# A change to a kernel

A Trainium2 kernel in Tile. Each change is traced through the code before it is run; then its result is given, and at the end why.

## The inputs

From the reference program:

~~~python
D_MODEL = 2048
BATCH = 1
SEQ = 256
DEPTH = 1
GRID_W = 64
D_MIX = D_MODEL
NH_A = 4
DH_A = D_MIX // 2 // NH_A
W_A = NH_A * DH_A
NH_B = 8
DH_B = (D_MIX - W_A) // NH_B
W_B = NH_B * DH_B
CHUNK = 64
WIN_ROWS_MAX = 8
WIN_COLS = 16
D_FF = ((8 * D_MODEL // 3 + 255) // 256) * 256
CONV_W = 3
N_MOD = 6
N_GATES = 4 * NH_A
IN_SIZES = (W_A, W_A, W_A, W_A, N_GATES, W_B, W_B, W_B)
IN_COLS = sum(IN_SIZES)
IN_SPLITS = tuple(int(s) for s in np.cumsum(IN_SIZES)[:-1])
EPS = 1e-6
DEPTH_2 = 2
N_MIXERS = 2
N_A = (DEPTH_2 + N_MIXERS - 1) // N_MIXERS
N_B = DEPTH_2 // N_MIXERS
NORM_EPS = 1e-6
SGU_BLOCK = 128
SGU_WIDTH = 2 * D_MODEL
SGU_GROUPS = 16
SGU_GROUP_DIM = SGU_WIDTH // SGU_GROUPS
MLA_HEADS = 16
Q_LORA_RANK = 448
KV_LORA_RANK = 512
QK_NOPE_DIM = 128
QK_ROPE_DIM = 64
V_HEAD_DIM = 128
MLA_WIDTH = MLA_HEADS * V_HEAD_DIM
ROPE_THETA = 10000.0
Q_BLOCK = 128
_drawn_inputs = setup_inputs
def setup_inputs(seed=0):
    out = dict(first_inputs(seed))
    for name, value in second_inputs(seed + 1).items():
        if name != "x":
            out[name + "_2"] = value
    return out
def setup_inputs(seed=0):
    import zlib
    import numpy as np
    out = dict(_drawn_inputs(seed))
    spreads = {}
    factors = {'g_norm1': 8.0,
     'g_head_a': 8.0,
     'rpb': 8.0,
     'g_norm2': 8.0,
     'conv_b': 8.0,
     'ada_b_2': 3.246,
     'post_g_2': 2.752,
     'sgu_norm_g_2': 6.012,
     'sgu_b_s_2': 5.077,
     'mla_q_norm_g_2': 8.0,
     'mla_kv_norm_g_2': 3.817}
    for name, (base, spread) in spreads.items():
        noise = np.random.default_rng([zlib.crc32(name.encode()), seed]).standard_normal(out[name].shape)
        drawn = base * np.exp(spread * noise) if base else spread * noise
        out[name] = __import__('jax').numpy.asarray(drawn.astype(out[name].dtype))
    for name, factor in factors.items():
        out[name] = (out[name] * factor).astype(out[name].dtype)
    return out
~~~

## The kernel

This version passes the check below. Parts that the changes do not touch are left out, as marked.

~~~python
from contextlib import ExitStack
import numpy as np
import concourse.bass as bass
import concourse.tile as tile
from concourse import mybir
from concourse._compat import with_exitstack
F32 = mybir.dt.float32
F32R = mybir.dt.float32r
AF = mybir.ActivationFunctionType
ALU = mybir.AluOpType
AX = mybir.AxisListType
PSUM = bass.MemoryType.PSUM
P = 128
S = 256
NB = 2
D = 2048
KD = D // P
DFF = 5632
KF = DFF // P
NCOL = 1024
KSUB = 2
PAIR = 2
EPS = 1e-6
EXP_SET = "natural_log_exp_and_others"
C_ID, C_UP, C_LO, C_WIN, C_COS, C_SIN, C_REV, C_ALL = 0, 128, 256, 384, 448, 512, 576, 704
def constants():
    c = np.zeros((P, C_ALL), np.float32)
    r = np.arange(P)
    c[:, C_ID:C_ID + P] = np.eye(P)
# ... lines 30 to 35 left out
    c[:, C_WIN:C_WIN + 64] = np.tile(np.where(inside, 0.0, 1e30), (2, 1))
# ... lines 37 to 43 left out
def net(ctx: ExitStack, tc: tile.TileContext, I, out: bass.AP, until=None):
    nc = tc.nc
    V, A, G, T, SY = nc.vector, nc.scalar, nc.gpsimd, nc.tensor, nc.sync
    def pool(name, bufs=1, stack=ctx, **kw):
        return stack.enter_context(tc.tile_pool(name=name, bufs=bufs, **kw))
    keep = pool("keep")
    wp = pool("wp")
    sm = pool("sm")
    ps = pool("ps", space=PSUM)
    def mm_bank():
        return ps.tile([P, 512], F32, tag="mm", name="mm", bufs=6)
    def ms_bank():
        return ps.tile([P, 512], F32, tag="ms", name="ms", bufs=2)
    def small(n, tag, bufs=4):
        return sm.tile([P, n], F32, tag=tag, name=tag, bufs=bufs)
    st_pool = [None]
    def stage8():
        return st_pool[0].tile([P, NB, NCOL], F32, tag="b8", name="b8", bufs=1)
    def scratch_hT():
        return keep.tile([P, 4, D], F32, tag="hT", name="scr")
    def w512(tag="w512", bufs=4):
        return sm.tile([P, 512], F32, tag=tag, name=tag, bufs=bufs)
    A.preload_act_table_set(EXP_SET)
    cst = keep.tile([P, C_ALL], F32, name="cst")
    vecT = keep.tile([P, 352 + 32], F32, name="vecT")
    x = keep.tile([P, NB, D], F32, name="x")
    ones = keep.tile([P, P], F32, name="ones")
    mhalf = keep.tile([P, 8], F32, name="mhalf")
    adaT = keep.tile([P, 12, KD], F32, name="adaT")
    cond = keep.tile([P, 2 * KD], F32, name="cond")
    mods = keep.tile([P, 5, KD], F32, name="mods")
    ident = cst[:, C_ID:C_ID + P]
    flip = cst[:, C_REV:C_REV + P]
    ones_r = keep.tile([P, P], F32R, name="ones_r")
    V.memset(ones, 1.0)
    V.tensor_copy(ones_r, ones)
    V.memset(mhalf, -0.5)
    rows = sm.tile([P, 4, P], F32, tag="w512", name="rows", bufs=4)
    G.memset(rows, 0.0)
    SY.dma_start(out=rows[0:16, 3, :], in_=I["c"].rearrange("o (k p) -> (o k) p", p=P))
    SY.dma_start(out=rows[16:32, 3, :], in_=I["c_2"].rearrange("o (k p) -> (o k) p", p=P))
    SY.dma_start(out=cst, in_=I["cst"])
    def fm(name, row0, blk, n, width=P, src=None):
        src = I[name] if src is None else src
        A.dma_start(out=rows[row0:row0 + n, blk, 0:width], in_=src)
    def load_vectors():
        flat = lambda n, p=P: I[n].rearrange("o (k p) -> (o k) p", p=p)
        fm("g_norm1", 0, 0, 16, src=flat("g_norm1"))
        fm("g_norm2", 16, 0, 16, src=flat("g_norm2"))
        fm("pre_g_2", 32, 0, 32, src=flat("pre_g_2"))
        fm("g_head_a", 64, 0, 8, src=flat("g_head_a"))
        fm("kv", 72, 0, 4, src=flat("mla_kv_norm_g_2"))
        fm("qn", 76, 0, 4, width=112, src=flat("mla_q_norm_g_2", 112))
        fm("bs", 80, 0, 16, src=I["sgu_b_s_2"][0])
        fm("gf", 96, 0, 16, src=I["g_final"].rearrange("(k p) -> k p", p=P))
        cw = I["conv_w"][0].rearrange("j (k p) -> (j k) p", p=P)
        fm("cw", 0, 1, 128, src=cw[0:128])
        fm("cw", 0, 2, 4, src=cw[128:132])
        fm("cb", 4, 2, 44, src=flat("conv_b"))
        fm("pg", 48, 2, 32, src=flat("post_g_2"))
        fm("ng", 80, 2, 32, src=flat("sgu_norm_g_2"))
    def transpose_vectors():
        pt = ms_bank()
        for b in range(3):
            n = (112, 128, 112)[b]
            T.transpose(pt[:, 112 * b + (16 if b == 2 else 0):][:, :n], rows[0:n, b, :], ident[0:n, 0:n])
        V.tensor_copy(vecT[:, 0:352], pt[:, 0:352])
    def vec(r0, n, blk=0):
        base = (0, 112, 240)[blk] + r0
        return vecT[:, base:base + n]
    load_vectors()
    pc = ms_bank()
    T.transpose(pc[:, 0:32], rows[0:32, 3, :], ident[0:32, 0:32])
    cT = small(32, "s32")
    V.tensor_copy(cT, pc[:, 0:32])
    e32 = small(32, "s32")
    A.activation(e32, cT, AF.Exp, scale=-1.0)
    V.tensor_scalar(out=e32, in0=e32, scalar1=1.0, scalar2=None, op0=ALU.add)
    V.reciprocal(e32, e32)
    V.tensor_mul(cond, cT, e32)
    def raw_tile():
        return wp.tile([P, KSUB * NCOL], F32, tag="raw", name="raw", bufs=4)
    ada_sets = [("w_ada", "b_ada", 0, j, 0) for j in range(6)] + [
        ("ada_w_2", "ada_b_2", l, j, 16) for l in range(2) for j in range(3)]
    def ada_unit(si, c0, width, new_raw):
        wn, bn, l, j, k0 = ada_sets[si]
        n0 = j * D + c0
        acc = wp.tile([P, NCOL], F32, tag="acc", name="acc", bufs=2)[:, 0:width]
        G.memset(acc, 0.0)
        SY.dma_start(out=acc[0:1, :], in_=I[bn][l:l + 1, n0:n0 + width])
        kpp = KSUB * NCOL // width
        for kp in range(KD // kpp):
            raw = new_raw().rearrange("p (k n) -> p k n", k=kpp)
            SY.dma_start(out=raw, in_=I[wn][l, kp * kpp * P:(kp + 1) * kpp * P, n0:n0 + width]
                         .rearrange("(k p) n -> p k n", p=P))
            for k in range(kpp):
                kb = kp * kpp + k
                V.scalar_tensor_tensor(out=acc, in0=raw[:, k, :], scalar=cond[:, k0 + kb:k0 + kb + 1], in1=acc,
                                       op0=ALU.mult, op1=ALU.add)
            if kp == KD // kpp - 1:
                pf = ms_bank()
                nb = width // P
                for b in range(nb):
                    T.matmul(pf[:, b:b + 1], lhsT=acc[:, b * P:(b + 1) * P], rhs=ones[:, 0:1], start=True, stop=True)
                V.tensor_copy(adaT[:, si, c0 // P:c0 // P + nb], pf[:, 0:nb])
            yield
    def ada_gen():
        for si in range(2, len(ada_sets)):
            for half in range(2):
                yield from ada_unit(si, half * NCOL, NCOL, raw_tile)
    ada = ada_gen()
    ada_state = {"done": 0, "credit": 0.0, "rate": 0.0, "head": None}
    def ada_step():
        try:
            next(ada)
            ada_state["done"] += 1
        except StopIteration:
            ada_state["rate"] = 0.0
    def ada_until(nsets):
        while ada_state["done"] < (nsets - 2) * 16:
            ada_step()
    def tick(amount):
        if ada_state["head"]:
            return ada_state["head"](amount)
        ada_state["credit"] += amount * ada_state["rate"]
        while ada_state["credit"] >= 1.0:
            ada_state["credit"] -= 1.0
            ada_step()
    def per_load(nn):
        return 4 if nn <= 512 else 2
    def products(ready, banks, nb, nk):
        for b in range(NB):
            bs = slice(b * P, (b + 1) * P)
            for k, pr, hi, lo, xh, xl in ready:
                for w, a, st, sp in ((hi, xh, k == 0, False), (lo, xh, False, False), (hi, xl, False, k == nk - 1)):
                    for c, bank in enumerate(banks[b]):
                        T.matmul(bank[:, 0:nb], lhsT=a[0:pr, bs], rhs=w[:, c * nb:(c + 1) * nb], start=st, stop=sp)
    def stream(W, ks, supers, lhs, evac, pre=None):
        gi = 0
        for groups in supers:
            banks = [[[mm_bank() for _ in range(nn // nb)] for _ in range(NB)] for _, nn, nb in groups]
            step = max(per_load(nn) for _, nn, _ in groups)
            for i0 in range(0, len(ks), step):
                if pre is not None:
                    pre(i0)
                for g, (n0, nn, nb) in enumerate(groups):
                    kpp = per_load(nn)
                    units, ready = 0, []
                    for i in range(i0, min(i0 + step, len(ks)), kpp):
                        m = min(kpp, len(ks) - i)
                        r0, pr = ks[i]
                        raw = raw_tile()
                        rv = raw[0:pr, 0:m * nn].rearrange("p (k n) -> p k n", k=m)
                        SY.dma_start(out=rv, in_=W[r0:r0 + m * pr, n0:n0 + nn].rearrange("(k p) n -> p k n", p=pr))
                        u = max(1, kpp // KSUB)
                        for k0 in range(0, m, u):
                            ku = min(u, m - k0)
                            hi = wp.tile([P, NCOL], F32R, tag="hi", name="hi", bufs=3)
                            lo = wp.tile([P, NCOL], F32R, tag="lo", name="lo", bufs=3)
                            src = raw[0:pr, k0 * nn:(k0 + ku) * nn]
                            A.copy(hi[0:pr, 0:ku * nn], src)
                            V.tensor_tensor(out=lo[0:pr, 0:ku * nn], in0=src, in1=hi[0:pr, 0:ku * nn].bitcast(F32),
                                            op=ALU.subtract)
                            for k in range(ku):
                                xh, xl = lhs(i + k0 + k, gi + g)
                                ready.append((i + k0 + k, pr, hi[0:pr, k * nn:(k + 1) * nn],
                                              lo[0:pr, k * nn:(k + 1) * nn], xh, xl))
                            units += 1
                            if units == PAIR or i + k0 + ku == min(i0 + step, len(ks)):
                                products(ready, banks[g], nb, len(ks))
                                units, ready = 0, []
                        tick(m * nn / (KSUB * NCOL))
            for g, (n0, nn, nb) in enumerate(groups):
                evac(gi, n0, banks[g])
                gi += 1
    def kblocks(rows_, p=P):
        return [(i * p, p) for i in range(rows_ // p)]
    def cgroups(c0, n, width=NCOL, nb=512):
        return [[(c0 + i * width, width, nb)] for i in range(n // width)]
    def cgroups_tail(c0, n):
        return cgroups(c0, n - NCOL) + cgroups(c0 + n - NCOL, NCOL, 512)
    def split_lhs(spool, srcT, order=None):
        have = {}
        def get(i, gi):
            if i % 2 == 0:
                kb = order[i] if order else i
                n = min(2, srcT.shape[1] - kb)
                h = spool.tile([P, 2, S], F32R, tag="sh", name="sh", bufs=3)
                l = spool.tile([P, 2, S], F32R, tag="sl", name="sl", bufs=3)
                A.copy(h[:, 0:n], srcT[:, kb:kb + n, :])
                V.tensor_tensor(out=l[:, 0:n], in0=srcT[:, kb:kb + n, :], in1=h[:, 0:n].bitcast(F32), op=ALU.subtract)
                have[0] = (h, l)
            h, l = have[0]
            return h[:, i % 2, :], l[:, i % 2, :]
        return get
    def row_bc(cols, dst):
        n = cols.shape[1]
        ch = sm.tile([P, 2, n], F32R, tag="ch", name="ch", bufs=2)
        V.tensor_copy(ch[:, 0], cols)
        V.tensor_tensor(out=ch[:, 1], in0=cols, in1=ch[:, 0].bitcast(F32), op=ALU.subtract)
        for c in range(0, n, 4):
            pt = ms_bank()
            for part in range(2):
                dg = sm.tile([P, 512], F32R, tag="w512", name="dg", bufs=4)
                V.tensor_tensor(out=dg.rearrange("p (a b) -> p a b", a=4),
                                in0=ident.unsqueeze(1).to_broadcast([P, 4, P]),
                                in1=ch[:, part, c:c + 4].bitcast(F32).unsqueeze(2).to_broadcast([P, 4, P]), op=ALU.mult)
                T.matmul(pt, lhsT=ones_r, rhs=dg, start=part == 0, stop=part == 1)
            A.copy(dst[:, c * P:(c + 4) * P], pt)
    def row_load(src, n0, n, dst):
        SY.dma_start(out=dst, in_=bass.AP(tensor=src.tensor, offset=n0, ap=[[0, P], [1, n]]))
    def rsqrt_mean(dst, sums, n, width):
        V.tensor_scalar(out=dst, in0=sums, scalar1=1.0 / n, scalar2=EPS, op0=ALU.mult, op1=ALU.add)
        G.tensor_tensor(out=dst, in0=dst, in1=mhalf[:, 0:width], op=ALU.pow)
    def ssq_acc(src, acc):
        j = w512("junk", 1)
        A.activation(j[:, 0:src.shape[-1]], src, AF.Square, accum_out=acc)
    def fold(parts):
        s = small(2, "s2")
        V.tensor_reduce(out=s, in_=parts, axis=AX.X, op=ALU.add)
        return s
    def to_hT(r, a, b, hh, hl, chunks=range(4), busy=False):
        for c in chunks:
            xs = sm.tile([P, NB, 512], F32, tag="xs", name="xs", bufs=2)
            for t in range(NB):
                V.tensor_scalar(out=xs[:, t], in0=x[:, t, c * 512:(c + 1) * 512], scalar1=r[:, t:t + 1], scalar2=None,
                                op0=ALU.mult)
            for k2 in range(2):
                pt = ms_bank()
                for k in range(2):
                    for t in range(NB):
                        T.transpose(pt[:, k * S + t * P:][:, :P], xs[:, t, (2 * k2 + k) * P:][:, :P], ident)
                kb = 4 * c + 2 * k2
                ht = w512()
                for k in range(2):
                    A.activation(ht[:, k * S:(k + 1) * S], pt[:, k * S:(k + 1) * S], AF.Identity,
                                 scale=a[:, kb + k:kb + k + 1], bias=b[:, kb + k:kb + k + 1])
                h3 = ht.rearrange("p (k s) -> p k s", k=2)
                (A.copy if busy else V.tensor_copy)(hh[:, kb:kb + 2, :], h3)
                V.tensor_tensor(out=hl[:, kb:kb + 2, :], in0=h3, in1=hh[:, kb:kb + 2, :].bitcast(F32), op=ALU.subtract)
    def new_hT():
        h = keep.tile([P, 2, KD, S], F32R, tag="hT", name="hT")
        return h[:, 0], h[:, 1]
    def scale_plus_one(dst, sc, g):
        V.scalar_tensor_tensor(out=dst, in0=sc, scalar=1.0, in1=g, op0=ALU.add, op1=ALU.mult)
    def evac_tm(banks, dst, nb=512, scale=None):
        for t in range(NB):
            for c, bk in enumerate(banks[t]):
                d = dst[:, t, c * nb:(c + 1) * nb]
                if scale is not None:
                    A.mul(d, bk[:, 0:nb], scale)
                elif c % 2:
                    V.tensor_copy(d, bk[:, 0:nb])
                else:
                    A.copy(d, bk[:, 0:nb])
    def transpose_pair(src, col, width=P, perm=None):
        pt = ms_bank()
        for k in range(2):
            for t in range(NB):
                T.transpose(pt[0:width, k * S + t * P:][:, :P], src[:, t, col + k * width:][:, :width], perm or ident)
        return pt
    def finish(t):
        with ExitStack():
            for b in range(NB):
                SY.dma_start(out=out[0, b * P:(b + 1) * P, :], in_=t[:, b, :])
    s0 = ctx.enter_context(ExitStack())
    head = pool("head", stack=s0)
    def head_raw():
        return head.tile([P, KSUB * NCOL], F32, tag="raw", name="raw", bufs=5)
    hh, hl = new_hT()
    r1 = small(2, "r1", 1)
    def load_x():
        for t in range(NB):
            SY.dma_start(out=x[:, t, :], in_=I["x"][0, t * P:(t + 1) * P, :])
        transpose_vectors()
        parts = small(8, "ssq")
        for t in range(NB):
            for c in range(4):
                ssq_acc(x[:, t, c * 512:(c + 1) * 512], parts[:, t * 4 + c:t * 4 + c + 1])
        rsqrt_mean(r1, fold(parts.rearrange("p (t c) -> p t c", t=NB)), D, 2)
    def head_gen():
        for q in range(4):
            for si in (1, 0):
                for _ in ada_unit(si, q * 512, 512, head_raw):
                    yield
            qs = slice(4 * q, 4 * q + 4)
            scale_plus_one(mods[:, 0, qs], adaT[:, 1, qs], vec(0, 16)[:, qs])
            to_hT(r1, mods[:, 0], adaT[:, 0], hh, hl, [q], busy=True)
            if q == 3:
                s0.close()
            yield
    head_steps = head_gen()
    head_state = {"n": 0, "credit": 0.0}
    def head_to(n):
        while head_state["n"] < n:
            next(head_steps)
            head_state["n"] += 1
    def head_part(i0):
        if i0 == 0:
            head_to(5)
            load_x()
        head_to(9 * (i0 // 4 + 1))
    def head_tick(amount):
        head_state["credit"] += 3.0 * amount
        n = min(int(head_state["credit"]), 36 - head_state["n"])
        head_state["credit"] -= n
        head_to(head_state["n"] + n)
    W = I["w_in"][0]
    s1 = ctx.enter_context(ExitStack())
    s2 = ExitStack()
    env = {}
    def open_stage_one():
        env["cat"] = pool("cat", stack=s1, reuse_waits="tile").tile([P, KD, S], F32, name="catT")
        env["f8"] = st_pool[0] = pool("f8", stack=s1.enter_context(s2), reuse_waits="tile")
    def fm_tile(name):
        if name not in env:
            env[name] = env["f8"].tile([P, 8, S], F32, tag="f8", name=name, bufs=4)
        return env[name]
    def tm_tile(name):
        return env["f8"].tile([P, NB, NCOL], F32, tag="f8", name=name, bufs=4)
    def lhs_h(i, gi):
        return hh[:, i, :], hl[:, i, :]
    def evac_fm(name, first=0, scale=None, perm=None):
        def go(gi, n0, banks):
            dstT = fm_tile(name)
            st = stage8()
            evac_tm(banks, st, scale=scale)
            for k in range(0, 4 * len(banks[0]), 2):
                pt = transpose_pair(st, k * P, perm=perm)
                (A.copy if k % 4 else V.tensor_copy)(dstT[:, first + k:first + k + 2, :].rearrange("p k s -> p (k s)"), pt)
        return go
    QB = dict(scale=-P ** -0.5, perm=flip)
    def evac_first(gi, n0, banks):
        if gi == 0:
            open_stage_one()
            evac_fm("kbT")(gi, n0, banks)
        else:
            evac_fm("qbT", 4, **QB)(gi, n0, banks)
    ada_state["head"] = head_tick
    stream(W, kblocks(D), [[(5136, NCOL, 512), (4624, 512, 512)]], lhs_h, evac_first, pre=head_part)
    ada_state.update(rate=0.81, head=None)
    bg = keep.tile([P, 16], F32, name="bg")
    gt = keep.tile([P, NB, 4, 4], F32, name="gt")
    SY.dma_start(out=bg, in_=bass.AP(tensor=I["b_gates"].tensor, offset=0, ap=[[0, P], [1, 16]]))
    def evac_gates(gi, n0, banks):
        for t in range(NB):
            V.tensor_tensor(out=gt[:, t].rearrange("p a b -> p (a b)"), in0=banks[t][0][:, 0:16], in1=bg, op=ALU.add)
        st = stage8()
        for t in range(NB):
            A.mul(st[:, t, 0:248], banks[t][0][:, 16:264], QB["scale"])
            A.mul(st[:, t, 248:512], banks[t][1][:, 0:264], QB["scale"])
        for k in range(0, 4, 2):
            pt = transpose_pair(st, k * P, perm=flip)
            (A.copy if k % 4 else V.tensor_copy)(fm_tile("qbT")[:, k:k + 2, :].rearrange("p k s -> p (k s)"), pt)
    stream(W, kblocks(D), [[(4096, 528, 264)]], lhs_h, evac_gates)
    kbT, qbT, catT = env["kbT"], env["qbT"], env["cat"]
    def gate_prep():
# ... lines 401 to 403 left out
        lf = keep.tile([P, 16], F32, name="lf")
        bc = keep.tile([P, 16], F32, name="bc")
        gs = keep.tile([P, 16], F32, name="gs")
        em = keep.tile([P, 16], F32, name="em")
        a = small(16, "s16")
        V.scalar_tensor_tensor(out=sh(a), in0=f, scalar=-1.0, in1=f, op0=ALU.mult, op1=ALU.max)
        A.activation(a, a, AF.Exp, scale=-1.0)
        A.activation(a, a, AF.Ln, bias=1.0)
        V.scalar_tensor_tensor(out=sh(lf), in0=f, scalar=0.0, in1=sh(a), op0=ALU.min, op1=ALU.subtract)
        up, lo = cst[:, C_UP:C_UP + P], cst[:, C_LO:C_LO + P]
# ... lines 414 to 422 left out
        V.tensor_tensor(out=sh(gs), in0=li, in1=sh(bc), op=ALU.subtract)
        pr = ms_bank()
# ... lines 425 to 427 left out
        ncm = keep.tile([4, 2, S], F32, name="ncm")
        pt = ms_bank()
        for d in range(2):
            cur = sm.tile([4, 2 * S], F32, tag="w512", name="scan", bufs=4)
# ... lines 432 to 435 left out
            while k < S:
                nxt = sm.tile([4, 2 * S], F32, tag="w512", name="scan", bufs=4)
# ... lines 438 to 445 left out
        V.tensor_tensor(out=em, in0=bc, in1=pt[:, 0:16], op=ALU.add)
        A.activation(em, em, AF.Exp, scale=-1.0)
        sel = keep.tile([4, 4, P], F32, name="sel")
# ... lines 449 to 454 left out
    for h in range(8):
        bt = sm.tile([P, 6, 64], F32, tag="w512", name="bt", bufs=4)
# ... lines 457 to 460 left out
        V.tensor_tensor(out=bt, in0=cst[:, C_WIN:C_WIN + 64].unsqueeze(1).to_broadcast([P, 6, 64]), in1=bt,
                        op=ALU.subtract)
# ... lines 463 to 494 left out
    hs = keep.tile([P, 4, NB], F32, name="hs")
    rh = keep.tile([P, 4, NB], F32, name="rh")
    for h in range(4):
        nbc = ms_bank()
        for d in range(2):
            T.matmul(nbc[:, d * S:(d + 1) * S], lhsT=sel[:, h, :], rhs=ncm[:, d, :], start=True, stop=True)
        sT = ms_bank()
        for s in range(NB):
            for k in range(2):
                T.matmul(sT[:, s * S:(s + 1) * S], lhsT=kaT[:, 2 * h + k, s * P:(s + 1) * P], rhs=qaT[:, 2 * h + k, :],
                         start=k == 0, stop=k == 1)
        pm = {}
        for d in range(2):
            for s in range(NB):
                full = d == s
                t0, tn = (0, S) if full else (s * P, P)
                e = sm.tile([P, S], F32, tag="w256", name="e", bufs=4)
                gcol = (s * 2 + d) * 4 + h
                V.tensor_scalar(out=e[:, 0:tn], in0=nbc[:, d * S + t0:d * S + t0 + tn], scalar1=gs[:, gcol:gcol + 1],
                                scalar2=0.0, op0=ALU.add, op1=ALU.min)
                A.activation(e[:, 0:tn], e[:, 0:tn], AF.Exp)
                dg = e[:, s * P - t0:s * P - t0 + P]
                sign = 1 if d == 0 else -1
                G.affine_select(out=dg, in_=dg, pattern=[[sign, P]], compare_op=ALU.is_ge, fill=0.0, base=0,
                                channel_multiplier=-sign)
                p_ = sm.tile([P, S], F32, tag="pm", name="pm", bufs=4)
# ... lines 521 to 525 left out
        num = sm.tile([P, NB, 2, 256], F32, tag="xs", name="num", bufs=2)
        den = small(4, "den").rearrange("p (t d) -> p t d", t=NB)
        pd = ms_bank()
        for t in range(NB):
            for d in range(2):
# ... lines 531 to 543 left out
        q = sm.tile([P, NB, 2], F32, tag="q4", name="q4", bufs=2)
        V.scalar_tensor_tensor(out=q, in0=den, scalar=-1.0, in1=den, op0=ALU.mult, op1=ALU.max)
        V.tensor_tensor(out=q, in0=q, in1=em.rearrange("p (t d h) -> p t d h", t=NB, d=2)[:, :, :, h], op=ALU.max)
# ... lines 547 to 571 left out
    if until == "cat":
        with tc.tile_pool(name="dbg", bufs=1) as dbg:
# ... lines 574 to 590 left out
    def flat8(t):
        return t.rearrange("p t n -> p (t n)")
    def reordered(W_, order):
        return [(kb * P, P) for kb in order]
    order = list(range(8, 16)) + list(range(8))
    parts = small(8, "ssq")
    with ExitStack() as s3:
# ... lines 598 to 600 left out
        W = I["w_out"][0]
        def gates_ready(gi, n0, banks):
            if gi == 0:
                ada_until(3)
                row_bc(adaT[:, 2], gate)
            residual(gate, parts)(gi, n0, banks)
        stream(W, reordered(W, order), cgroups_tail(0, D), get, gates_ready)
    s1.close()
    if until == "x1":
        return finish(x)
    ada_until(5)
    ada_state["rate"] = 0.4
    r2 = small(2, "s2")
    rsqrt_mean(r2, fold(parts.rearrange("p (t c) -> p t c", t=NB)), D, 2)
    scale_plus_one(mods[:, 1], adaT[:, 4], vec(16, 16))
    hh, hl = new_hT()
    to_hT(r2, mods[:, 1], adaT[:, 3], hh, hl)
    s1 = ctx.enter_context(ExitStack())
    glu_p = pool("glu", stack=s1)
    glu = glu_p.tile([P, KF, S], F32, name="glu")
    s2 = s1.enter_context(ExitStack())
    st_pool[0] = pool("st2", stack=s2)
    cwT = vecT[:, 112:112 + 132]
    cbT = vecT[:, 112 + 132:112 + 176]
    def evac_g(gi, n0, banks):
        nch = len(banks[0])
        st = stage8()
        evac_tm(banks, st)
        for k in range(0, 4 * nch, 2):
            fb = (n0 - DFF) // P + k
            pt = transpose_pair(st, k * P)
            t1 = w512()
            for j in range(2):
                f = fb + j
# ... lines 635 to 641 left out
    def evac_u(gi, n0, banks):
        nch = len(banks[0])
        st = stage8()
        evac_tm(banks, st)
        for k in range(0, 4 * nch, 2):
            fb = n0 // P + k
            pt = transpose_pair(st, k * P)
            gl = glu[:, fb:fb + 2, :].rearrange("p k s -> p (k s)")
            V.tensor_tensor(out=gl, in0=gl, in1=pt, op=ALU.mult)
    W = I["w_up"][0]
# ... lines 652 to 662 left out
    with ExitStack() as s3:
# ... lines 664 to 668 left out
        def evac_down(gi, n0, banks):
            if gi == 0:
                ada_until(6)
                row_bc(adaT[:, 5], gate)
            residual(gate, parts, parts2, gfin)(gi, n0, banks)
        stream(I["w_down"][0], kblocks(DFF), cgroups_tail(0, D), get, evac_down)
# ... lines 675 to 677 left out
    m1 = small(2, "s2")
    V.tensor_scalar(out=m1, in0=s1_, scalar1=1.0 / D, scalar2=EPS, op0=ALU.mult, op1=ALU.add)
    r3 = small(2, "r3", 1)
    V.tensor_scalar(out=r3, in0=s2_, scalar1=1.0 / D, scalar2=None, op0=ALU.mult)
    V.scalar_tensor_tensor(out=r3, in0=m1, scalar=EPS, in1=r3, op0=ALU.mult, op1=ALU.add)
    G.tensor_tensor(out=r3, in0=r3, in1=mhalf[:, 0:2], op=ALU.pow)
    rf = keep.tile([P, 2], F32, name="rf")
    G.tensor_tensor(out=rf, in0=m1, in1=mhalf[:, 0:2], op=ALU.pow)
    ada_until(8)
    scale_plus_one(mods[:, 2], adaT[:, 7], vec(32, 16))
    hh, hl = new_hT()
    to_hT(r3, mods[:, 2], adaT[:, 6], hh, hl)
    for t in range(NB):
        V.tensor_scalar(out=x[:, t, :], in0=x[:, t, :], scalar1=rf[:, t:t + 1], scalar2=None, op0=ALU.mult)
    if until == "x2":
        return finish(x)
    SW = 4096
    s1 = ctx.enter_context(ExitStack())
    sg = pool("sg", stack=s1)
    v = sg.tile([P, NB, SW], F32, name="v")
    wsT = sg.tile([P, 16, P], F32, name="wsT")
    stats = sg.tile([P, NB, 8, 6], F32, name="stats")
    s2 = s1.enter_context(ExitStack())
    st_pool[0] = pool("st3", stack=s2)
    ws = stage8().rearrange("p t n -> p (t n)").rearrange("p (g s) -> p g s", g=16)
    SY.dma_start(out=ws, in_=I["sgu_w_s_2"][0].rearrange("g t s -> t g s"))
    V.memset(ws[0:64, :, 64:128], 0.0)
    for g in range(0, 16, 4):
        pt = ms_bank()
        for j in range(4):
            T.transpose(pt[:, j * P:(j + 1) * P], ws[:, g + j, :], ident)
        A.copy(wsT[:, g:g + 4, :].rearrange("p g t -> p (g t)"), pt)
    def evac_v(gi, n0, banks):
        for t in range(NB):
            for c in range(2):
                n = n0 - SW + c * 512
                A.activation(v[:, t, n:n + 512], banks[t][c], AF.Gelu)
                V.bn_stats(out=stats[:, t, n // 512, :], in_=v[:, t, n:n + 512])
    W = I["sgu_w_in_2"][0]
    stream(W, kblocks(D), cgroups(SW, SW), lhs_h, evac_v)
    mv = small(4, "mv", 1).rearrange("p (t m) -> p t m", t=NB)
    vr = small(4, "vr")
    for t in range(NB):
        V.bn_aggr(out=mv[:, t, :], in_=stats[:, t])
    V.tensor_scalar(out=vr[:, 0:2], in0=mv[:, :, 1], scalar1=EPS, scalar2=None, op0=ALU.add)
    G.tensor_tensor(out=vr[:, 0:2], in0=vr[:, 0:2], in1=mhalf[:, 0:2], op=ALU.pow)
    V.scalar_tensor_tensor(out=vr[:, 2:4], in0=mv[:, :, 0], scalar=-1.0, in1=vr[:, 0:2], op0=ALU.mult, op1=ALU.mult)
    bsT = vec(80, 16)
    for hf in range(2):
        ng = flat8(stage8())
        row_load(I["sgu_norm_g_2"], hf * D, D, ng)
        for t in range(NB):
            for c in range(4):
                n = hf * D + c * 512
                vc = v[:, t, n:n + 512]
                V.tensor_scalar(out=vc, in0=vc, scalar1=vr[:, t:t + 1], scalar2=vr[:, 2 + t:3 + t], op0=ALU.mult,
                                op1=ALU.add)
                V.tensor_tensor(out=vc, in0=vc, in1=ng[:, c * 512:(c + 1) * 512], op=ALU.mult)
                pt = ms_bank()
                for j in range(2):
                    T.matmul(pt[:, j * 256:(j + 1) * 256], lhsT=wsT[:, n // 256 + j, :], rhs=vc[:, j * 256:(j + 1) * 256],
                             start=True, stop=True)
                for j in range(2):
                    A.activation(vc[:, j * 256:(j + 1) * 256], pt[:, j * 256:(j + 1) * 256], AF.Identity,
                                 bias=bsT[:, n // 256 + j:n // 256 + j + 1])
    def evac_mul(func, c0):
        def go(gi, n0, banks):
            for t in range(NB):
                for c in range(2):
                    n = n0 - c0 + c * 512
                    o = w512()
                    A.activation(o, banks[t][c], func)
                    V.tensor_tensor(out=v[:, t, n:n + 512], in0=v[:, t, n:n + 512], in1=o, op=ALU.mult)
        return go
# ... lines 752 to 754 left out
    yT = keep.tile([P, 32, S], F32, tag="hT", name="yT")
    for k in range(0, 32, 2):
        pt = transpose_pair(v, k * P)
        (A.copy if k % 4 else V.tensor_copy)(yT[:, k:k + 2, :].rearrange("p k s -> p (k s)"), pt)
    if until == "sgu":
        SY.dma_start(out=out[0, 0:P, :], in_=v[:, 0, 0:D])
        SY.dma_start(out=out[0, P:S, :], in_=v[:, 1, D:])
        return
    def post_residual(yb, gp, gsrc, psrc, nsets):
        sums = small(8, "ssq")
        def go(gi, n0, banks):
            if gi == 0:
                ada_until(nsets)
                gm = small(16, "gm", 2)
                V.tensor_tensor(out=gm, in0=gsrc, in1=psrc, op=ALU.mult)
                row_bc(gm, gp)
            for t in range(NB):
                for c, bk in enumerate(banks[t]):
                    n = n0 + c * 512
                    ssq_acc(bk, sums[:, t * 4 + n // 512:t * 4 + n // 512 + 1])
                    V.tensor_tensor(out=yb[:, t, n:n + 512], in0=bk, in1=gp[:, n:n + 512], op=ALU.mult)
        def end(sums_x):
            ry = small(2, "s2")
            rsqrt_mean(ry, fold(sums.rearrange("p (t c) -> p t c", t=NB)), D, 2)
            for t in range(NB):
                for c in range(4):
                    xc = x[:, t, c * 512:(c + 1) * 512]
                    V.scalar_tensor_tensor(out=xc, in0=yb[:, t, c * 512:(c + 1) * 512], scalar=ry[:, t:t + 1], in1=xc,
                                           op0=ALU.mult, op1=ALU.add)
                    if sums_x is not None:
                        ssq_acc(xc, sums_x[:, t * 4 + c:t * 4 + c + 1])
                    else:
                        SY.dma_start(out=out[0, t * P:(t + 1) * P, c * 512:(c + 1) * 512], in_=xc)
        return go, end
    parts = small(8, "ssq")
    with ExitStack() as s3:
        sp = pool("sp3", stack=s3, reuse_waits="tile")
        get = split_lhs(sp, yT)
        gp = v[:, 0, D:2 * D]
        yb = v[:, :, 0:D]
        go, end = post_residual(yb, gp, adaT[:, 8], vec(48, 16, 2), 9)
        stream(I["sgu_w_out_2"][0], kblocks(SW), cgroups_tail(0, D), get, go)
        end(parts)
    s1.close()
    if until == "x3":
        return finish(x)
    r4 = small(2, "s2")
    rsqrt_mean(r4, fold(parts.rearrange("p (t c) -> p t c", t=NB)), D, 2)
    ada_until(11)
    scale_plus_one(mods[:, 3], adaT[:, 10], vec(48, 16))
    hh, hl = new_hT()
    to_hT(r4, mods[:, 3], adaT[:, 9], hh, hl)
    s1 = ctx.enter_context(ExitStack())
    ml = pool("ml", stack=s1)
    s2 = s1.enter_context(ExitStack())
    st_pool[0] = pool("st4", stack=s2)
    oT = ml.tile([P, 16, S], F32, name="oT")
    krT = ml.tile([P, 2, S], F32, name="krT")
    mk = ml.tile([P, S], F32, name="mk")
    V.memset(mk, 0.0)
    V.memset(mk[0:64, 192:256], 1e30)
    V.memset(krT, 0.0)
    cos = cst[:, C_COS:C_COS + 64].rearrange("p (b i) -> p b i", b=NB)
    sin = cst[:, C_SIN:C_SIN + 64].rearrange("p (b i) -> p b i", b=NB)
    def rope(dst, src):
        n = src.shape[2]
        cb = cos.unsqueeze(2).to_broadcast([P, NB, n, 32])
        sb = sin.unsqueeze(2).to_broadcast([P, NB, n, 32])
        a, b = src[:, :, :, 0:32], src[:, :, :, 32:64]
        for half, (f0, f1, op) in enumerate(((cb, sb, ALU.subtract), (sb, cb, ALU.add))):
            tmp = ml.tile([P, NB, 4, 32], F32, tag="rope", name="rope", bufs=2)
            tn, d = tmp[:, :, 0:n, :], dst[:, :, :, half * 32:(half + 1) * 32]
            V.tensor_tensor(out=d, in0=a, in1=f0, op=ALU.mult)
            V.tensor_tensor(out=tn, in0=b, in1=f1, op=ALU.mult)
            V.tensor_tensor(out=d, in0=d, in1=tn, op=op)
    cqhl = ml.tile([P, 2, 4, S], F32R, name="cqhl")
    ckhl = ml.tile([P, 2, 4, S], F32R, name="ckhl")
    def evac_lat(gi, n0, banks):
        st = stage8()
        evac_tm(banks, st)
        s4 = small(4, "s4")
        for t in range(NB):
            ssq_acc(st[:, t, 0:448], s4[:, t:t + 1])
            ssq_acc(st[:, t, 448:960], s4[:, 2 + t:3 + t])
        r = small(4, "s4")
        V.tensor_scalar(out=r[:, 0:2], in0=s4[:, 0:2], scalar1=1.0 / 448, scalar2=EPS, op0=ALU.mult, op1=ALU.add)
        V.tensor_scalar(out=r[:, 2:4], in0=s4[:, 2:4], scalar1=1.0 / 512, scalar2=EPS, op0=ALU.mult, op1=ALU.add)
        G.tensor_tensor(out=r, in0=r, in1=mhalf[:, 0:4], op=ALU.pow)
        kr2 = ml.tile([P, NB, P], F32, tag="kr2", name="kr2", bufs=1)
        for t in range(NB):
            V.tensor_scalar(out=st[:, t, 0:448], in0=st[:, t, 0:448], scalar1=r[:, t:t + 1], scalar2=None, op0=ALU.mult)
            V.tensor_scalar(out=st[:, t, 448:960], in0=st[:, t, 448:960], scalar1=r[:, 2 + t:3 + t], scalar2=None,
                            op0=ALU.mult)
        rope(kr2[:, :, 0:64].unsqueeze(2), st[:, :, 960:1024].unsqueeze(2))
        V.tensor_copy(kr2[:, :, 64:P], kr2[:, :, 0:64])
        for hl_, col, w, g0 in ((cqhl, 0, 112, 76), (ckhl, 448, P, 72)):
            for k in range(0, 4, 2):
                pt = transpose_pair(st, col + k * w, w)
                f = w512()
                for j in range(2):
                    A.mul(f[0:w, j * S:(j + 1) * S], pt[0:w, j * S:(j + 1) * S], vec(g0 + k + j, 1)[0:w])
                f3 = f.rearrange("p (k s) -> p k s", k=2)[0:w]
                V.tensor_copy(hl_[0:w, 0, k:k + 2, :], f3)
                V.tensor_tensor(out=hl_[0:w, 1, k:k + 2, :], in0=f3, in1=hl_[0:w, 0, k:k + 2, :].bitcast(F32),
                                op=ALU.subtract)
        pt = ms_bank()
        for t in range(NB):
            T.transpose(pt[:, t * P:(t + 1) * P], kr2[:, t, :], ident)
        for j in range(2):
            V.tensor_copy(krT[j * 64:(j + 1) * 64, j, :], pt[j * 64:(j + 1) * 64, 0:S])
    def evac_z(gi, n0, banks):
        st = stage8()
        for t in range(NB):
            for c in range(2):
                A.activation(st[:, t, c * 512:(c + 1) * 512], banks[t][c], AF.Silu)
        for k in range(0, 8, 2):
            pt = transpose_pair(st, k * P)
            kb = (n0 - 1024) // P + k
            (A.copy if k % 4 else V.tensor_copy)(oT[:, kb:kb + 2, :].rearrange("p k s -> p (k s)"), pt)
    W = I["mla_w_in_2"][0]
    stream(W, kblocks(D), [[(0, NCOL, 512)]], lhs_h, evac_lat)
    stream(W, kblocks(D), cgroups(1024, D), lhs_h, evac_z)
    def lhs_of(hl_):
        return lambda i, gi: (hl_[:, 0, i, :], hl_[:, 1, i, :])
    QS = float(192 ** -0.5)
    A.preload_act_table_set(EXP_SET)
    hscr = keep.tile([P, 2, 4096], F32, tag="hT", name="hscr")
    for hg in range(4):
# ... lines 883 to 887 left out
        def evac_q(gi, n0, banks):
# ... lines 889 to 893 left out
            qr = ml.tile([P, NB, 4, 64], F32, tag="qr", name="qr", bufs=1)
# ... lines 895 to 907 left out
        def evac_kv(gi, n0, banks):
            st = sm.tile([P, NB, 4, P], F32, tag="xs", name="kst", bufs=2)
# ... lines 910 to 952 left out
        SY.dma_start(out=out[0, 0:P, :], in_=oT[:, 0:8, :].rearrange("p k s -> p (k s)"))
        SY.dma_start(out=out[0, P:S, :], in_=oT[:, 8:16, :].rearrange("p k s -> p (k s)"))
# ... lines 955 to 965 left out
_INS = ["x", "c", "w_ada", "b_ada", "g_norm1", "w_in", "b_gates", "g_head_a", "rpb", "w_out", "g_norm2", "w_up",
# ... lines 967 to 969 left out
def kernel(**inputs):
# ... lines 971 to 974 left out
    for name in _INS + ["cst"]:
        a = constants() if name == "cst" else np.ascontiguousarray(inputs[name])
        arrays[f"in_{name}_dram"] = a
        args[name] = nc.dram_tensor(f"in_{name}_dram", a.shape, mybir.dt.from_np(a.dtype), kind="ExternalInput").ap()
    o = nc.dram_tensor("out_0_dram", (1, S, D), F32, kind="ExternalOutput").ap()
# ... lines 980 to 984 left out
~~~

## The check

Each version is built for the chip and then run in the instruction-level simulator with its race detector on. The run must end, and the outputs must be finite and agree with the reference within bounds. A version can fail by a data race, a semaphore race, a deadlock, NaN or inf, wrong values, a read of memory that it has not written, or a refusal by the build. The simulator fills memory that was never written with NaN and refuses most reads of bytes that still belong to an earlier tile. Tile gives a tile its slot at its first write; tiles of one tag take their slots in the order in which the code first writes them, while other ready work may be reordered; a deadlock over slots is found when the kernel is built. The race detector takes semaphore waits and drains, with what follows from them, as order. Queue order serves between TensorE's matmuls and transposes, except in the row-tile case below; on another engine it does not order a compute instruction's write after an earlier compute instruction's read, whatever the distance. It also counts as data races, when nothing orders them, two engines on one PSUM bank and 32-partition quadrant, reads included; two matmuls from different row tiles of one tiling mode into one bank and quadrant; and two Pool instructions in which different Q7 cores both read or both write the same 16 partitions, the cores being counted from each operand's start partition. A wait on an engine's compute instruction covers its earlier compute instructions. Most reads of SBUF or PSUM bytes last written under another tensor's name are refused, padding included.

## Change 1, to the kernel above

~~~diff
--- before.py
+++ after.py
@@ -1,4 +1,4 @@
-from contextlib import ExitStack
+from contextlib import ExitStack, nullcontext
 import numpy as np
 import concourse.bass as bass
 import concourse.tile as tile
@@ -20,6 +20,7 @@
 NCOL = 1024
 KSUB = 2
 PAIR = 2
+SKIP = 4
 EPS = 1e-6
 EXP_SET = "natural_log_exp_and_others"
 C_ID, C_UP, C_LO, C_WIN, C_COS, C_SIN, C_REV, C_ALL = 0, 128, 256, 384, 448, 512, 576, 704
@@ -70,6 +71,7 @@
     ones = keep.tile([P, P], F32, name="ones")
     mhalf = keep.tile([P, 8], F32, name="mhalf")
     adaT = keep.tile([P, 12, KD], F32, name="adaT")
+    biasT = keep.tile([P, 12, KD], F32, name="biasT")
     cond = keep.tile([P, 2 * KD], F32, name="cond")
     mods = keep.tile([P, 5, KD], F32, name="mods")
     ident = cst[:, C_ID:C_ID + P]
@@ -80,6 +82,7 @@
     V.memset(mhalf, -0.5)
     rows = sm.tile([P, 4, P], F32, tag="w512", name="rows", bufs=4)
     G.memset(rows, 0.0)
+    brows = sm.tile([96, 2, P], F32, tag="w512", name="brows", bufs=4)
     SY.dma_start(out=rows[0:16, 3, :], in_=I["c"].rearrange("o (k p) -> (o k) p", p=P))
     SY.dma_start(out=rows[16:32, 3, :], in_=I["c_2"].rearrange("o (k p) -> (o k) p", p=P))
     SY.dma_start(out=cst, in_=I["cst"])
@@ -87,6 +90,8 @@
         src = I[name] if src is None else src
         A.dma_start(out=rows[row0:row0 + n, blk, 0:width], in_=src)
     def load_vectors():
+        A.dma_start(out=brows[:, 0, :], in_=I["b_ada"].rearrange("o (k p) -> (o k) p", p=P))
+        A.dma_start(out=brows[:, 1, :], in_=I["ada_b_2"].rearrange("o (k p) -> (o k) p", p=P))
         flat = lambda n, p=P: I[n].rearrange("o (k p) -> (o k) p", p=p)
         fm("g_norm1", 0, 0, 16, src=flat("g_norm1"))
         fm("g_norm2", 16, 0, 16, src=flat("g_norm2"))
@@ -102,6 +107,11 @@
         fm("cb", 4, 2, 44, src=flat("conv_b"))
         fm("pg", 48, 2, 32, src=flat("post_g_2"))
         fm("ng", 80, 2, 32, src=flat("sgu_norm_g_2"))
+    def transpose_biases():
+        pt = ms_bank()
+        for j in range(2):
+            T.transpose(pt[:, j * 96:(j + 1) * 96], brows[:, j, :], ident[0:96, 0:96])
+        V.tensor_copy(biasT.rearrange("p s k -> p (s k)"), pt[:, 0:192])
     def transpose_vectors():
         pt = ms_bank()
         for b in range(3):
@@ -123,14 +133,11 @@
     V.tensor_mul(cond, cT, e32)
     def raw_tile():
         return wp.tile([P, KSUB * NCOL], F32, tag="raw", name="raw", bufs=4)
-    ada_sets = [("w_ada", "b_ada", 0, j, 0) for j in range(6)] + [
-        ("ada_w_2", "ada_b_2", l, j, 16) for l in range(2) for j in range(3)]
+    ada_sets = [("w_ada", 0, j, 0) for j in range(6)] + [("ada_w_2", l, j, 16) for l in range(2) for j in range(3)]
     def ada_unit(si, c0, width, new_raw):
-        wn, bn, l, j, k0 = ada_sets[si]
+        wn, l, j, k0 = ada_sets[si]
         n0 = j * D + c0
         acc = wp.tile([P, NCOL], F32, tag="acc", name="acc", bufs=2)[:, 0:width]
-        G.memset(acc, 0.0)
-        SY.dma_start(out=acc[0:1, :], in_=I[bn][l:l + 1, n0:n0 + width])
         kpp = KSUB * NCOL // width
         for kp in range(KD // kpp):
             raw = new_raw().rearrange("p (k n) -> p k n", k=kpp)
@@ -138,14 +145,18 @@
                          .rearrange("(k p) n -> p k n", p=P))
             for k in range(kpp):
                 kb = kp * kpp + k
-                V.scalar_tensor_tensor(out=acc, in0=raw[:, k, :], scalar=cond[:, k0 + kb:k0 + kb + 1], in1=acc,
-                                       op0=ALU.mult, op1=ALU.add)
+                cs = cond[:, k0 + kb:k0 + kb + 1]
+                if kb == 0:
+                    V.tensor_scalar(out=acc, in0=raw[:, k, :], scalar1=cs, scalar2=None, op0=ALU.mult)
+                else:
+                    V.scalar_tensor_tensor(out=acc, in0=raw[:, k, :], scalar=cs, in1=acc, op0=ALU.mult, op1=ALU.add)
             if kp == KD // kpp - 1:
                 pf = ms_bank()
                 nb = width // P
                 for b in range(nb):
                     T.matmul(pf[:, b:b + 1], lhsT=acc[:, b * P:(b + 1) * P], rhs=ones[:, 0:1], start=True, stop=True)
-                V.tensor_copy(adaT[:, si, c0 // P:c0 // P + nb], pf[:, 0:nb])
+                V.tensor_tensor(out=adaT[:, si, c0 // P:c0 // P + nb], in0=pf[:, 0:nb],
+                                in1=biasT[:, si, c0 // P:c0 // P + nb], op=ALU.add)
             yield
     def ada_gen():
         for si in range(2, len(ada_sets)):
@@ -162,13 +173,28 @@
     def ada_until(nsets):
         while ada_state["done"] < (nsets - 2) * 16:
             ada_step()
+    def stage(total, rate):
+        ada_state.update(total=total, at=0.0, rate=rate, head=None)
     def tick(amount):
         if ada_state["head"]:
             return ada_state["head"](amount)
+        ada_state["at"] += amount
         ada_state["credit"] += amount * ada_state["rate"]
+        if ada_state["at"] < 3.0 or ada_state["at"] > ada_state["total"] - 2.0:
+            return
         while ada_state["credit"] >= 1.0:
             ada_state["credit"] -= 1.0
             ada_step()
+    def after_norm():
+        if last_xs:
+            last_xs[1] -= 1
+            if last_xs[1] == 0:
+                ins = last_xs[0]
+                last_xs.clear()
+                return nullcontext()
+            if last_xs[1] < 3:
+                return tc.issue_after(last_xs[0].ins)
+        return nullcontext()
     def per_load(nn):
         return 4 if nn <= 512 else 2
     def products(ready, banks, nb, nk):
@@ -202,8 +228,9 @@
                             lo = wp.tile([P, NCOL], F32R, tag="lo", name="lo", bufs=3)
                             src = raw[0:pr, k0 * nn:(k0 + ku) * nn]
                             A.copy(hi[0:pr, 0:ku * nn], src)
-                            V.tensor_tensor(out=lo[0:pr, 0:ku * nn], in0=src, in1=hi[0:pr, 0:ku * nn].bitcast(F32),
-                                            op=ALU.subtract)
+                            with after_norm():
+                                V.tensor_tensor(out=lo[0:pr, 0:ku * nn], in0=src, in1=hi[0:pr, 0:ku * nn].bitcast(F32),
+                                                op=ALU.subtract)
                             for k in range(ku):
                                 xh, xl = lhs(i + k0 + k, gi + g)
                                 ready.append((i + k0 + k, pr, hi[0:pr, k * nn:(k + 1) * nn],
@@ -262,12 +289,15 @@
         s = small(2, "s2")
         V.tensor_reduce(out=s, in_=parts, axis=AX.X, op=ALU.add)
         return s
+    last_xs = []
     def to_hT(r, a, b, hh, hl, chunks=range(4), busy=False):
         for c in chunks:
             xs = sm.tile([P, NB, 512], F32, tag="xs", name="xs", bufs=2)
             for t in range(NB):
-                V.tensor_scalar(out=xs[:, t], in0=x[:, t, c * 512:(c + 1) * 512], scalar1=r[:, t:t + 1], scalar2=None,
-                                op0=ALU.mult)
+                ins = V.tensor_scalar(out=xs[:, t], in0=x[:, t, c * 512:(c + 1) * 512], scalar1=r[:, t:t + 1],
+                                      scalar2=None, op0=ALU.mult)
+            if c == 0:
+                last_xs[:] = [ins, SKIP]
             for k2 in range(2):
                 pt = ms_bank()
                 for k in range(2):
@@ -313,6 +343,7 @@
     hh, hl = new_hT()
     r1 = small(2, "r1", 1)
     def load_x():
+        transpose_biases()
         for t in range(NB):
             SY.dma_start(out=x[:, t, :], in_=I["x"][0, t * P:(t + 1) * P, :])
         transpose_vectors()
@@ -381,7 +412,7 @@
             evac_fm("qbT", 4, **QB)(gi, n0, banks)
     ada_state["head"] = head_tick
     stream(W, kblocks(D), [[(5136, NCOL, 512), (4624, 512, 512)]], lhs_h, evac_first, pre=head_part)
-    ada_state.update(rate=0.81, head=None)
+    stage(60, 0.83)
     bg = keep.tile([P, 16], F32, name="bg")
     gt = keep.tile([P, NB, 4, 4], F32, name="gt")
     SY.dma_start(out=bg, in_=bass.AP(tensor=I["b_gates"].tensor, offset=0, ap=[[0, P], [1, 16]]))
@@ -508,7 +539,7 @@
             for s in range(NB):
                 full = d == s
                 t0, tn = (0, S) if full else (s * P, P)
-                e = sm.tile([P, S], F32, tag="w256", name="e", bufs=4)
+                e = sm.tile([P, S], F32, tag="w256", name="e", bufs=3)
                 gcol = (s * 2 + d) * 4 + h
                 V.tensor_scalar(out=e[:, 0:tn], in0=nbc[:, d * S + t0:d * S + t0 + tn], scalar1=gs[:, gcol:gcol + 1],
                                 scalar2=0.0, op0=ALU.add, op1=ALU.min)
@@ -609,7 +640,7 @@
     if until == "x1":
         return finish(x)
     ada_until(5)
-    ada_state["rate"] = 0.4
+    stage(132, 0.4)
     r2 = small(2, "s2")
     rsqrt_mean(r2, fold(parts.rearrange("p (t c) -> p t c", t=NB)), D, 2)
     scale_plus_one(mods[:, 1], adaT[:, 4], vec(16, 16))
@@ -684,6 +715,7 @@
     rf = keep.tile([P, 2], F32, name="rf")
     G.tensor_tensor(out=rf, in0=m1, in1=mhalf[:, 0:2], op=ALU.pow)
     ada_until(8)
+    stage(128, 0.4)
     scale_plus_one(mods[:, 2], adaT[:, 7], vec(32, 16))
     hh, hl = new_hT()
     to_hT(r3, mods[:, 2], adaT[:, 6], hh, hl)
@@ -699,20 +731,23 @@
     stats = sg.tile([P, NB, 8, 6], F32, name="stats")
     s2 = s1.enter_context(ExitStack())
     st_pool[0] = pool("st3", stack=s2)
-    ws = stage8().rearrange("p t n -> p (t n)").rearrange("p (g s) -> p g s", g=16)
-    SY.dma_start(out=ws, in_=I["sgu_w_s_2"][0].rearrange("g t s -> t g s"))
-    V.memset(ws[0:64, :, 64:128], 0.0)
-    for g in range(0, 16, 4):
-        pt = ms_bank()
-        for j in range(4):
-            T.transpose(pt[:, j * P:(j + 1) * P], ws[:, g + j, :], ident)
-        A.copy(wsT[:, g:g + 4, :].rearrange("p g t -> p (g t)"), pt)
+    def spatial_weights():
+        ws = stage8().rearrange("p t n -> p (t n)").rearrange("p (g s) -> p g s", g=16)
+        SY.dma_start(out=ws, in_=I["sgu_w_s_2"][0].rearrange("g t s -> t g s"))
+        G.memset(ws[0:64, :, 64:128], 0.0)
+        for g in range(0, 16, 4):
+            pt = ms_bank()
+            for j in range(4):
+                T.transpose(pt[:, j * P:(j + 1) * P], ws[:, g + j, :], ident)
+            A.copy(wsT[:, g:g + 4, :].rearrange("p g t -> p (g t)"), pt)
     def evac_v(gi, n0, banks):
         for t in range(NB):
             for c in range(2):
                 n = n0 - SW + c * 512
                 A.activation(v[:, t, n:n + 512], banks[t][c], AF.Gelu)
                 V.bn_stats(out=stats[:, t, n // 512, :], in_=v[:, t, n:n + 512])
+        if gi == 0:
+            spatial_weights()
     W = I["sgu_w_in_2"][0]
     stream(W, kblocks(D), cgroups(SW, SW), lhs_h, evac_v)
     mv = small(4, "mv", 1).rearrange("p (t m) -> p t m", t=NB)
@@ -801,6 +836,7 @@
     r4 = small(2, "s2")
     rsqrt_mean(r4, fold(parts.rearrange("p (t c) -> p t c", t=NB)), D, 2)
     ada_until(11)
+    stage(50, 0.6)
     scale_plus_one(mods[:, 3], adaT[:, 10], vec(48, 16))
     hh, hl = new_hT()
     to_hT(r4, mods[:, 3], adaT[:, 9], hh, hl)
@@ -811,9 +847,6 @@
     oT = ml.tile([P, 16, S], F32, name="oT")
     krT = ml.tile([P, 2, S], F32, name="krT")
     mk = ml.tile([P, S], F32, name="mk")
-    V.memset(mk, 0.0)
-    V.memset(mk[0:64, 192:256], 1e30)
-    V.memset(krT, 0.0)
     cos = cst[:, C_COS:C_COS + 64].rearrange("p (b i) -> p b i", b=NB)
     sin = cst[:, C_SIN:C_SIN + 64].rearrange("p (b i) -> p b i", b=NB)
     def rope(dst, src):
@@ -830,6 +863,9 @@
     cqhl = ml.tile([P, 2, 4, S], F32R, name="cqhl")
     ckhl = ml.tile([P, 2, 4, S], F32R, name="ckhl")
     def evac_lat(gi, n0, banks):
+        G.memset(mk, 0.0)
+        G.memset(mk[0:64, 192:256], 1e30)
+        G.memset(krT, 0.0)
         st = stage8()
         evac_tm(banks, st)
         s4 = small(4, "s4")
~~~

### Trace

1. The diff, in order.
- Imports `nullcontext`; adds `SKIP = 4`.
- `keep`: new `biasT` [P,12,KD] F32, 768 B per partition.
- `sm` tag `w512`: new `brows` [96,2,P], 1024 B in a 2048 B slot.
- `load_vectors`: two more ACT DMAs into `brows`.
- New `transpose_biases`: one `ms` bank, columns 0:192, copied to `biasT`.
- `ada_sets` loses the bias name. `ada_unit` loses the memset and bias DMA on `acc`, starts with `tensor_scalar`, and evacuates with an add of `biasT`.
- `stage`, `tick`: new counters `total`, `at`. `after_norm`, `last_xs`: NoSync edges for `lo` subtractions.
- `to_hT` records its last `xs` instruction. `load_x` calls `transpose_biases()`.
- `stage(60, 0.83)`, `(132, 0.4)`, `(128, 0.4)`, `(50, 0.6)`. Tag `w256` goes from 4 to 3 bufs.
- `spatial_weights` moves into `evac_v` at gi 0, with its memset on Pool. The `mk` and `krT` memsets move into `evac_lat`, on Pool.

2. Bias layout. `b_ada` holds 6·2048 values, so `(o k)` gives 96 rows; row 16j+k belongs to set j. `ada_b_2` has o = 2 and k = 48, so row 48l+16j+k. After the transposes its column is 96+48l+16j+k, and set index 6+3l+j times 16 gives 96+48l+16j. These match. The transpose takes in [96,128], identity [96,96] and out [128,96], which is legal. Columns 0:192 of one bank are all written before the copy. Layout correct.

3. `acc` without its memset. At kb = 0, `V.tensor_scalar(out=acc, ...)` writes all 128 partitions and the whole width; kb = 1..15 accumulate. The ones-matmul then sums the partitions. The bias formerly sat in partition 0 and was summed once; now it is added once at evacuation. The removed blocks took along the Pool-to-DMA wait and the DMA-to-DVE wait on `acc`; nothing else leaned on them, since the first writer is now the DVE. The add reads one PSUM operand, `pf`, and one SBUF operand, legal for VectorE.

4. Who writes `biasT` before its first read? The only writer is `V.tensor_copy(biasT.rearrange(...), pt[:, 0:192])` inside `transpose_biases`, and its only call is the first line of `load_x`. `load_x` is called only in `head_part`:
`if i0 == 0: head_to(5); load_x()`.
So five head steps are traced before the writer.

5. Those five steps by hand. `head_gen` starts with q = 0, si = 1: `ada_unit(1, 0, 512, head_raw)`. kpp = 2·1024/512 = 4, and KD//kpp = 4, so kp runs 0..3 with one yield each.
- Step 1: kp = 0, kb 0..3.
- Step 2: kp = 1, kb 4..7.
- Step 3: kp = 2, kb 8..11.
- Step 4: kp = 3, kb 12..15. Now `kp == KD // kpp - 1` holds: `pf = ms_bank()`, nb = 4, four matmuls, then `V.tensor_tensor(out=adaT[:, 1, 0:4], in0=pf[:, 0:4], in1=biasT[:, 1, 0:4], op=ALU.add)`.
- Step 5: si = 0, kp = 0.
Only afterwards does `load_x` trace the writer.

6. Could something else trace the writer earlier or fill `biasT`? `head_to` has no earlier caller: `stream` calls `pre(i0)` before the first load and before any `tick`. `load_vectors()` near the top only fills `rows` and `brows`. No memset of `biasT` exists. The printed setup before the stream contains no other call. Could scheduling move the copy ahead of the add? Dependencies follow trace order, so the later write stands behind the earlier read as a write-after-read. Nothing makes the read wait for the write. The read of `biasT[:, 1, 0:4]` therefore touches bytes that no instruction has written. This is independent of input values and of the omitted parts.

7. Middle and last units. si = 0, q = 0 reaches its add at step 8, after `load_x`, and is correct; so are q = 1..3 and all sets from 2 on. Only the first four blocks of set 1 are hit. If execution went on, they would pass through `scale_plus_one` into `mods[:, 0, 0:4]` and the activation scale, carrying NaN into `hh`.

8. Slots of `w512`. `rows` takes the first slot, `brows` the second, and both are released through `load_x`. The Square scratch uses its own tag `junk`. `to_hT` takes `w512` tiles only at step 9, after `load_x`, with releases behind it. No slot cycle appears.

9. `after_norm`. `last_xs` = [ins, 4]; the first `lo` leaves 3 and gets no edge, the second leaves 2 and the third leaves 1 with an edge, the fourth clears the list. Each edge runs from an earlier traced DVE instruction to a later one, so it points forward. `last_xs` is bound before the first call, since `stream` first runs later.

10. `tick`. `stage` sets `total` and `at` before the head is removed; before that, `tick` returns through `head_tick`. Sets still complete through `ada_until`, whatever the pacing.

11. Moved blocks. `wsT` is written in `evac_v` at gi 0 and read after that stream. `ws` takes the `b8` slot of `st3` before the `ng` tiles. The Pool memset covers partitions 0..63, aligned, after the DMA into the same tile, which Tile tracks. `mk` and `krT` are SBUF, so Pool may write them; the `krT` copies come later in the same `evac_lat`. Their later readers stand in left-out lines, after this stream.

12. Space. `biasT` adds 768 B; dropping one `w256` buffer ([P,256] F32) frees 1024 B, and `brows` fits an existing slot size. Net growth is negative.

13. Weighing. The slots, edges, pacing and moved memsets close. The fault in steps 4 to 6 is certain on every schedule and is met within the first head steps: the add reads `biasT` before its only writer. NaN downstream would be a consequence of that same read, so the unwritten read ranks first. The forecast is a failure by reading memory never written.

Verdict before the run: it reads memory that it has not written, or goes out of bounds (chance of passing: 3 in 100).

### Result

The version read memory that it had not written, or went out of bounds.

~~~text
RuntimeError: Attempt to read data for sbuf tensor biasT_74 (id: 12) accessed memory that's uninitialized
~~~

## Trying a fix

Step 6 of the trace found this fault. The message's `biasT_74` is the `keep` tile `biasT`, read as `biasT[:, 1, 0:4]` by the add in head step 4, inside `head_to(5)`, before `load_x` fills it. The transposes must be called ahead of `head_to(5)`.

~~~diff
--- before.py
+++ after.py
@@ -344,5 +344,4 @@
     r1 = small(2, "r1", 1)
     def load_x():
-        transpose_biases()
         for t in range(NB):
             SY.dma_start(out=x[:, t, :], in_=I["x"][0, t * P:(t + 1) * P, :])
@@ -372,4 +371,5 @@
     def head_part(i0):
         if i0 == 0:
+            transpose_biases()
             head_to(5)
             load_x()
~~~

`transpose_biases` now writes all 192 columns of `biasT` before any `ada_unit` is traced, so every bias add reads written bytes. Its inputs, `brows` and `cst`, are loaded earlier. The `ms` order becomes `pc`, biases, `pf`, each bank drained by its own copy or add, so no slot cycle arises. What remains is a second fault hidden behind the first, in the pacing, the NoSync edges or the moved Pool memsets; the trace closes these, though some readers are left out. Chance of passing: 87 in 100.

The patched version passed the check.

The run confirms that the bias transposes ahead of `head_to(5)` remove the unwritten read, and no second fault appeared in the check; the patched version was not run on a chip. The patch cures the fault and keeps all of change 1 except the call's place inside `load_x`. It gives up only the chance to trace the first five head steps ahead of the transposes. By the printed order, a call after the `cond` setup, before the stream, would also serve (not run).

## Why change 1 failed

Tile takes dependencies in the order in which the code is traced, so it can make a later write wait for an earlier read but never the read for that write. This follows from the order of the calls together with the message, which does not name the reading instruction; the add in the fourth head step is the only printed read traced before the writer. Before the change each unit loaded its own bias into `acc`, so no call order mattered. A chip would be harmed too (not run): the add would take whatever bytes SBUF held, spoiling four blocks of `adaT` set 1, which feed `mods` and then `hh`.

The trace in hindsight. Step 1 is inexact where it says that `to_hT` records its last `xs` instruction: under `if c == 0` it records only the second one of chunk 0, which changes no conclusion. Steps 4 to 6 decided it. The recount agrees: four yields per unit, the si = 0 add at step 8 after `load_x`, edges on the second and third `lo`, and 768 bytes added against 1024 freed. The patched version keeps every other part of the change, so the result settles the doubts on the bias layout, the `w512` slots, the `after_norm` edges, the pacing and the moved Pool memsets as far as this check goes. The later readers of `mk` and `krT` stood in left-out lines, as step 11 says.

To carry over. When a value formerly loaded inside a generator's unit is moved into a separately filled tile, count the generator steps driven before the call that fills it, and check that the first step reading the tile comes after that call.
